# A change to a kernel

A Trainium2 kernel in raw Bass for eight cores. Each change is traced through the code before it is run; then its result is given, and at the end why.

## The inputs

From the reference program:

~~~python
D_MODEL = 2048
BATCH = 2
SEQ = 4096
DEPTH = 1
ATTN_WIDTH = D_MODEL // 2
ATTN_HEAD_DIM = 128
N_ATTN_HEADS = ATTN_WIDTH // ATTN_HEAD_DIM
SSM_WIDTH = D_MODEL - ATTN_WIDTH
SSM_HEAD_DIM = 64
N_SSM_HEADS = SSM_WIDTH // SSM_HEAD_DIM
N_SSM_GROUPS = 2
SSM_HEADS_PER_GROUP = N_SSM_HEADS // N_SSM_GROUPS
D_STATE = 128
SSM_CONV = 4
SSM_CHUNK = 256
SSM_CONV_CH = SSM_WIDTH + 2 * N_SSM_GROUPS * D_STATE
MOBA_BLOCK = 256
MOBA_TOPK = 3
MOBA_Q_CHUNK = 32
REL_BUCKETS = 32
REL_MAX_DIST = 128
FFN_DIM = 5632
FFN_CONV = 3
IN_COLS = 3 * ATTN_WIDTH + 2 * SSM_WIDTH + 2 * N_SSM_GROUPS * D_STATE + N_SSM_HEADS
EPS = 1e-6
def setup_inputs(seed: int = 0) -> dict:
    key = jax.random.key(seed)
    ks = jax.random.split(key, 24)
    f32 = jnp.float32
    nrm = lambda k, shape, sc: jax.random.normal(k, shape, f32) * sc
    dt0 = jnp.exp(jax.random.uniform(ks[10], (DEPTH, N_SSM_HEADS), f32)
                  * (math.log(0.1) - math.log(0.001)) + math.log(0.001))
    return {
        'x': nrm(ks[0], (BATCH, SEQ, D_MODEL), 1.0),
        'c': nrm(ks[1], (BATCH, D_MODEL), 1.0),
        'w_ada': nrm(ks[2], (DEPTH, D_MODEL, 6 * D_MODEL), 0.5 * D_MODEL ** -0.5),
        'b_ada': nrm(ks[3], (DEPTH, 6 * D_MODEL), 0.01),
        'norm_mix_g': 1.0 + nrm(ks[4], (DEPTH, D_MODEL), 0.05),
        'w_in': nrm(ks[5], (DEPTH, D_MODEL, IN_COLS), D_MODEL ** -0.5),
        'rel_bias': nrm(ks[6], (REL_BUCKETS, N_ATTN_HEADS), 0.2),
        'attn_norm_g': 1.0 + nrm(ks[7], (DEPTH, ATTN_WIDTH), 0.05),
        'conv_ssm_w': nrm(ks[8], (DEPTH, SSM_CONV, SSM_CONV_CH), SSM_CONV ** -0.5),
        'conv_ssm_b': nrm(ks[9], (DEPTH, SSM_CONV_CH), 0.01),
        'dt_bias': dt0 + jnp.log(-jnp.expm1(-dt0)),
        'a_log': jnp.log(jax.random.uniform(ks[11], (DEPTH, N_SSM_HEADS), f32, 1.0, 16.0)),
        'd_skip': 1.0 + nrm(ks[12], (DEPTH, N_SSM_HEADS), 0.1),
        'ssm_norm_g': 1.0 + nrm(ks[13], (DEPTH, SSM_WIDTH), 0.05),
        'w_out': nrm(ks[14], (DEPTH, ATTN_WIDTH + SSM_WIDTH, D_MODEL), (ATTN_WIDTH + SSM_WIDTH) ** -0.5),
        'norm_ffn_g': 1.0 + nrm(ks[15], (DEPTH, D_MODEL), 0.05),
        'w_up': nrm(ks[16], (DEPTH, D_MODEL, 2 * FFN_DIM), D_MODEL ** -0.5),
        'conv_ffn_w': nrm(ks[17], (DEPTH, FFN_CONV, 2 * FFN_DIM), FFN_CONV ** -0.5),
        'conv_ffn_b': nrm(ks[18], (DEPTH, 2 * FFN_DIM), 0.01),
        'w_down': nrm(ks[19], (DEPTH, FFN_DIM, D_MODEL), FFN_DIM ** -0.5),
        'final_norm_g': 1.0 + nrm(ks[20], (D_MODEL,), 0.05),
    }
~~~

## The kernel

This version passes the check below. Parts that the changes do not touch are left out, as marked.

~~~python
import numpy as np
import concourse.bass as bass
import concourse.mybir as mybir
from concourse.bass_utils import run_bass_kernel_spmd
F32 = mybir.dt.float32
BF16 = mybir.dt.bfloat16
AF = mybir.ActivationFunctionType
ALU = mybir.AluOpType
AX = mybir.AxisListType
D = 2048
NT = 32
OWN0 = 23
NOWN = 9
FFN = 5632
NCT = 44
EPS = 1e-6
# ... lines 17 to 23 left out
class Steps:
    def __init__(self, nc, label, names):
        self.sem = nc.alloc_semaphore(label)
        self.names = list(names)
        self.index = {k: i for i, k in enumerate(self.names)}
        assert len(self.index) == len(self.names), label
        self.given = 0
    def step(self, *name):
        assert self.names[self.given % len(self.names)] == name, (name, self.names[self.given % len(self.names)])
        self.given += 1
        return 1
    def at(self, name, i=0):
        return self.sem, i * len(self.names) + self.index[name] + 1
class Banks:
    def __init__(self, names, banks):
        self.names, self.banks = list(names), list(banks)
        self.index = {k: i for i, k in enumerate(self.names)}
    def at(self, name, i=0):
        return self.banks[(i * len(self.names) + self.index[name]) % len(self.banks)]
    def before(self, name, i=0):
        n = i * len(self.names) + self.index[name] - len(self.banks)
        return (self.names[n % len(self.names)], n // len(self.names)) if n >= 0 else None
class Loads:
    def __init__(self, nc, label, slots):
        self.sems = [nc.alloc_semaphore("%s%d" % (label, i)) for i in range(slots)]
        self.slots = slots
    def sem(self, n):
        return self.sems[n % self.slots]
    def landed(self, n):
        return self.sems[n % self.slots], 16 * (n // self.slots + 1)
class Plan:
    def __init__(self, nc, off, end):
        self.nc, self.off, self.end = nc, off, end
    def tile(self, name, cols, dtype):
        size = cols * (4 if dtype == F32 else 2)
        t = self.nc.alloc_sbuf_tensor_at(name, [128, cols], dtype, offset=self.off)
        self.off += (size + 31) // 32 * 32
        assert self.off <= self.end, (name, self.off)
        return t[:, :]
def build_nc():
    nc = bass.Bass("TRN2", target_bir_lowering=False)
    def din(name, shape):
        return nc.dram_tensor(name, list(shape), F32, kind="ExternalInput").ap()
    xl = din("xl", [4096, D])
    smalls = din("smalls", [128, 560])
    consts = din("consts", [128, 512])
    eall_d = din("eall", [16, 2048])
    w_ada = din("w_ada", [D, 6 * D])
    b_ada = din("b_ada", [1, 6 * D])
    vecs = din("vecs", [3, D])
    w_in = din("w_in", [D, IN_COLS])
# ... lines 75 to 98 stand in the diff
    c_arr = sm[:, 48:64]
    dtb = sm[:, 64:80]
    alog = sm[:, 80:96]
    dsk = sm[:, 96:112]
    rb31 = sm[:, 112:120]
    gcat = sm[:, 120:136]
    cw_ssm = sm[:, 136:184]
    cb_ssm = sm[:, 184:196]
# ... lines 107 to 112 stand in the diff
    mk5 = M.tile("mk5", 80, F32)
    ssq_a = M.tile("ssq_a", NOWN * 8, F32)
    ssq_s = M.tile("ssq_s", NOWN * 4, F32)
    junk = M.tile("junk", 256, BF16)
    stat = M.tile("stat", 16, F32)
    base0 = M.off
    fence = nc.alloc_semaphore("fence")
    def meet(e, n):
        e.drain().then_inc(fence, 1)
        e.wait_ge(fence, 5 * n)
    def bcast(src_row):
        return src_row.partition_broadcast(128)[:, 0, :]
    e32 = M.tile("e32", 2048, F32)
    M.off = base0
    NWA = 6
    M.off = base0 + 8192
    wA = [M.tile("wA%d" % i, 2048, F32) for i in range(NWA)]
    mrow = M.tile("mrow", 2048, F32)
    consts_in = nc.alloc_semaphore("consts_in")
# ... lines 132 to 134 left out
    wa_mm = nc.alloc_semaphore("wa_mm")
    brow_in = nc.alloc_semaphore("brow_in")
    mod_add = nc.alloc_semaphore("mod_add")
    modv_out = nc.alloc_semaphore("modv_out")
# ... lines 139 to 144 left out
        sp.dma_start(out=cst, in_=consts[:, :]).then_inc(consts_in, 16)
        sp.dma_start(out=sm, in_=smalls[:, :]).then_inc(consts_in, 16)
        sp.dma_start(out=e32[0:16, :], in_=eall_d[:, :]).then_inc(consts_in, 16)
# ... lines 148 to 154 left out
    def ada_act(act):
# ... lines 156 to 158 left out
        for m in range(6):
# ... lines 160 to 162 left out
            act.dma_start(out=modv[m:m + 1, :], in_=mrow[0:1, :]).then_inc(modv_out, 16)
    def ada_pe(pe):
        pe.wait_ge(*set_a.at(("silu",)))
        for m in range(6):
            for k in range(16):
                n = m * 16 + k
                pe.wait_ge(*wa_in.landed(n))
                for c in range(4):
                    if k == 0 and m > 0:
                        pe.wait_ge(mod_add, 4 * (m - 1) + c + 1)
                    mm = pe.matmul(PS[ACC[c]][0:1, :], sc_silu[:, k:k + 1], wA[n % NWA][:, c * 512:(c + 1) * 512], start=(k == 0), stop=(k == 15))
                mm.then_inc(wa_mm, 1)
    def ada_dve(dve):
        dve.wait_ge(consts_in, 48)
        dve.tensor_copy(out=ident16, in_=ident32).then_inc(set_v.sem, set_v.step("ident"))
        dve.tensor_copy(out=eall16[0:16, :], in_=e32[0:16, :]).then_inc(set_v.sem, set_v.step("eall"))
        dve.wait_ge(*set_a.at(("aexp",)))
        dve.tensor_scalar(out=a_neg, in0=a_neg, scalar1=-1.0, scalar2=None, op0=ALU.mult).then_inc(set_v.sem, set_v.step("aneg"))
# ... lines 181 to 187 left out
        for m in range(6):
            dve.wait_ge(brow_in, 16 * (m + 1))
            dve.wait_ge(wa_mm, 16 * (m + 1))
            for c in range(4):
                dve.tensor_tensor(out=mrow[0:1, c * 512:(c + 1) * 512], in0=PS[ACC[c]][0:1, :], in1=mrow[0:1, c * 512:(c + 1) * 512], op=ALU.add).then_inc(mod_add, 1)
    M.off = base0
# ... lines 194 to 202 left out
    mod_in = nc.alloc_semaphore("mod_in")
    gs_ready = nc.alloc_semaphore("gs_ready")
# ... lines 205 to 208 left out
    def norm_sp(sp):
        sp.dma_start(out=xt[0], in_=bcast(vecs[0:1, :])).then_inc(x_in.sem(0), 16)
        sp.dma_start(out=gs_m, in_=bcast(modv[1:2, :])).then_inc(mod_in, 16)
        sp.dma_start(out=sh_m, in_=bcast(modv[0:1, :])).then_inc(mod_in, 16)
        sp.dma_start(out=xt[1], in_=xl_t[0]).then_inc(x_in.sem(1), 16)
# ... lines 214 to 219 left out
    def norm_act(act):
        for t in range(NT):
            x = xt[(t + 1) % 2]
            act.wait_ge(*x_in.landed(t + 1))
            if t > 0:
                act.wait_ge(*nrm_v.at(("mean",), t - 1))
            act.activation(out=junkbig, in_=x, func=AF.Square, accum_out=stat[:, 0:1]).then_inc(nrm_a.sem, nrm_a.step("sq"))
            act.wait_ge(*nrm_v.at(("mean",), t))
            act.activation(out=stat[:, 1:2], in_=stat[:, 1:2], func=AF.Sqrt).then_inc(nrm_a.sem, nrm_a.step("sqrt"))
            act.wait_ge(*nrm_p.at(("T", 0), t))
            pv = PS[nrm_b.at(("T", 0), t)][:, :].bitcast(BF16).rearrange("p (k t) -> p k t", k=8)
            act.activation(out=hTv[:, 0:8, t * 128:(t + 1) * 128], in_=pv, func=AF.Copy).then_inc(nrm_a.sem, nrm_a.step("ev"))
    def norm_dve(dve):
        dve.wait_ge(*x_in.landed(0))
        dve.wait_ge(mod_in, 32)
        dve.scalar_tensor_tensor(out=gs_m, in0=gs_m, scalar=1.0, in1=xt[0], op0=ALU.add, op1=ALU.mult).then_inc(gs_ready, 1)
        dve.wait_ge(gs_ready, 1)
        for t in range(NT):
            x = xt[(t + 1) % 2]
            dve.wait_ge(*nrm_a.at(("sq",), t))
            if t > 0:
                dve.wait_ge(*nrm_v.at(("xg",), t - 1))
            dve.tensor_scalar(out=stat[:, 1:2], in0=stat[:, 0:1], scalar1=1.0 / D, scalar2=EPS, op0=ALU.mult, op1=ALU.add).then_inc(nrm_v.sem, nrm_v.step("mean"))
            dve.wait_ge(*nrm_a.at(("sqrt",), t))
            dve.reciprocal(out=stat[:, 1:2], in_=stat[:, 1:2]).then_inc(nrm_v.sem, nrm_v.step("rec"))
# ... lines 245 to 254 left out
            dve.tensor_copy(out=hTv[:, 8:16, t * 128:(t + 1) * 128], in_=pv).then_inc(nrm_v.sem, nrm_v.step("ev"))
    def norm_pe(pe):
        for t in range(NT):
            pe.wait_ge(*nrm_v.at(("h16",), t))
            for half in range(2):
# ... lines 260 to 263 left out
                for kk in range(8):
                    kc = half * 8 + kk
                    mm = pe.transpose(pv[:, kk, :], h16[t % 2][:, kc * 128:(kc + 1) * 128], ident16)
                mm.then_inc(nrm_p.sem, nrm_p.step("T", half))
    M.off = baseB
# ... lines 269 to 277 left out
    PT = [M.tile("PT%d" % i, 512, BF16) for i in range(2)]
# ... lines 279 to 292 left out
    pe_names = [("K", tc) for tc in range(8)] + [("V", tg) for tg in range(8)] + [("Q", ci) for ci in range(3)]
# ... lines 294 to 296 left out
    act_names = [("wv",)] + [("k", tc) for tc in range(8)] + [("q", ci) for ci in range(3)]
    dve_names = [("wk",), ("wq",)] + [("ks", tc) for tc in range(8)] + [("v", tg) for tg in range(8)] + [("q16", ci) for ci in range(3)]
# ... lines 299 to 344 left out
    def heads_pe(pe):
# ... lines 346 to 350 left out
        for h in range(8):
            pe.wait_ge(*hd_v.at(("wk",), h))
            for tc in range(8):
                ps = take(("K", tc), h)
                for kc in range(16):
                    mm = pe.matmul(ps[:, :], wkv[:, kc, :], hTv[:, kc, tc * 512:(tc + 1) * 512], start=(kc == 0), stop=(kc == 15))
                mm.then_inc(hd_p.sem, hd_p.step("K", tc))
            pe.wait_ge(*hd_a.at(("wv",), h))
            for tg in range(8):
                ps = take(("V", tg), h)
                for tt in range(4):
                    t = tg * 4 + tt
                    for kc in range(16):
                        mm = pe.matmul(ps[:, tt * 128:(tt + 1) * 128], hTv[:, kc, t * 128:(t + 1) * 128], wvv[:, kc, :], start=(kc == 0), stop=(kc == 15))
                mm.then_inc(hd_p.sem, hd_p.step("V", tg))
            pe.wait_ge(*hd_v.at(("wq",), h))
            for ci, (qt0, nq) in enumerate(CHUNKS):
                ps = take(("Q", ci), h)
                W = nq * 128
                for kc in range(16):
                    mm = pe.matmul(ps[:, 0:W], wqv[:, kc, :], hTv[:, kc, qt0 * 128:qt0 * 128 + W], start=(kc == 0), stop=(kc == 15))
# ... lines 372 to 383 left out
            for ci, (qt0, nq) in enumerate(CHUNKS):
                W = nq * 128
                c0 = (qt0 - OWN0) * 128
                def scores(kt):
                    ps = take(("S", ci, kt), h)
# ... lines 389 to 396 left out
                for kt in range(NKT[ci]):
# ... lines 398 to 402 left out
                    for j in range(nq):
                        qblk = (qt0 + j) // 2
                        if kb <= qblk:
                            mm = pe.matmul(PS[ACC[j]][:, 0:129], PT[sl][:, j * 128:(j + 1) * 128], Vv[:, kt, 0:129], start=(kt == 0), stop=(kt == 2 * qblk + 1))
                    mm.then_inc(hd_p.sem, hd_p.step("PV", ci, kt))
    def heads_act(act):
        for h in range(8):
# ... lines 410 to 416 left out
            for ci, (qt0, nq) in enumerate(CHUNKS):
                W = nq * 128
# ... lines 419 to 421 left out
            for ci, (qt0, nq) in enumerate(CHUNKS):
                W = nq * 128
# ... lines 424 to 444 left out
                    act.activation(out=junk[:, 0:128], in_=osb[n % 2], func=AF.Square, accum_out=ssq_a[:, qi * 8 + h:qi * 8 + h + 1]).then_inc(hd_a.sem, hd_a.step("sq", ci, j))
# ... lines 446 to 448 left out
    def heads_dve(dve):
        dve.memset(Vv[:, :, 128:130], 1.0).then_inc(ones_set, 1)
        for h in range(8):
# ... lines 452 to 465 left out
            for ci, (qt0, nq) in enumerate(CHUNKS):
                W = nq * 128
# ... lines 468 to 488 left out
            for ci, (qt0, nq) in enumerate(CHUNKS):
                W = nq * 128
# ... lines 491 to 507 left out
    M.off = baseB
    wst2 = M.tile("wst2", 2048, F32)
    M.off = baseB
# ... lines 511 to 514 left out
    M.off = baseB + 8192
# ... lines 516 to 552 left out
    pe_names, act_names, bank_names = [], [], []
    dve_names = [("w", i) for i in range(7)] + [("s0",)] + [("u0", u) for u in range(4)]
# ... lines 555 to 623 left out
    def ssd_pe(pe):
        for hg in range(4):
# ... lines 626 to 634 left out
            for what, tc, *more in ssd_walk():
                db = tc % 2
                if what == "MM":
                    for u in range(4 if tc >= 5 else 3):
                        ps = take(("M", tc, u))
                        for kc in range(16):
                            mm = pe.matmul(ps[:, :], wsrc[u][:, kc, :], hTv[:, kc, tc * 512:(tc + 1) * 512], start=(kc == 0), stop=(kc == 15))
                        mm.then_inc(sd_p.sem, sd_p.step("M", tc, u))
                elif what == "CV":
# ... lines 644 to 646 left out
                    ps = take(("X", tc, u))
                    pe.wait_ge(*sd_a.at(("s", tc, u), hg))
                    for tt in range(4):
                        if u < 2:
                            mm = pe.transpose(ps[:, tt * 128:(tt + 1) * 128], xhT[:, tt * 128:(tt + 1) * 128], ident32)
                        else:
                            mm = pe.transpose(ps[:, 0:256].bitcast(BF16)[:, tt * 128:(tt + 1) * 128], BT16[db][:, tt * 128:(tt + 1) * 128], ident16)
                    mm.then_inc(sd_p.sem, sd_p.step("X", tc, u))
                elif what == "Z":
                    for tt in range(4):
# ... lines 657 to 660 left out
                        for kc in range(16):
                            mm = pe.matmul(PS[7][:, lo:260], hTv[:, kc, t * 128:(t + 1) * 128], wzdv[:, kc, lo:260], start=(kc == 0), stop=(kc == 15))
# ... lines 663 to 670 left out
                elif what == "D":
                    for half in range(2):
                        ps = take(("D", tc, half))
# ... lines 674 to 676 left out
                        for c in range(2):
                            tt = 2 * half + c
                            mm = pe.matmul(ps[:, c * 256:(c + 1) * 256], Btok[db][:, tt * 128:(tt + 1) * 128], Xd[:, tt * 256:(tt + 1) * 256], start=True, stop=True)
                        mm.then_inc(sd_p.sem, sd_p.step("D", tc, half))
                else:
                    tt = more[0]
                    so = tt % 2
                    ps = take(("O", tc, tt))
# ... lines 685 to 689 left out
                    for r in range(4):
                        mm = pe.matmul(PS[4 + so][:, r * 128:(r + 1) * 128], lhsD4s[so][:, r * 128:(r + 1) * 128], tri, start=True, stop=True)
                    mm.then_inc(sd_p.sem, sd_p.step("L", tc, tt))
                    pe.wait_ge(*sd_v.at(("mt", tc, tt), hg))
                    for r in range(4):
                        mm = pe.matmul(PS[6][:, r * 64:(r + 1) * 64], MT4s[so][:, r * 128:(r + 1) * 128], xh16[db][:, tt * 256 + r * 64:tt * 256 + (r + 1) * 64], start=True, stop=True)
# ... lines 696 to 708 left out
                        act.activation(out=ubuf[u][:, 4:516], in_=PS[sd_b.at(("M", tc, u), hg)][:, :], func=AF.Copy).then_inc(sd_a.sem, sd_a.step("u", tc, u))
# ... lines 710 to 720 left out
                        act.activation(out=xh16[db].rearrange("p (t c) -> p t c", t=4)[:, :, u * 128:(u + 1) * 128], in_=PS[sd_b.at(("X", tc, u), hg)][:, :].rearrange("p (t c) -> p t c", t=4), func=AF.Copy).then_inc(sd_a.sem, sd_a.step("x", tc, u))
# ... lines 722 to 786 left out
                        dve.tensor_copy(out=Btok[db], in_=PS[sd_b.at(("X", tc, 2), hg)][:, 0:256].bitcast(BF16)).then_inc(sd_v.sem, sd_v.step("bt", tc))
# ... lines 788 to 815 left out
                        dve.tensor_tensor(out=S32, in0=S32, in1=PS[sd_b.at(("D", tc, tt // 2), hg)][:, c:c + 256], op=ALU.add).then_inc(sd_v.sem, sd_v.step("sa", tc, tt))
# ... lines 817 to 826 left out
                    dve.tensor_tensor(out=Gm, in0=pso[:, 256:384], in1=tri, op=ALU.mult).then_inc(sd_v.sem, sd_v.step("gm", tc, tt))
# ... lines 828 to 845 left out
    regH = regX + NCT * 512 * 4
    M.off = regH
# ... lines 848 to 850 left out
    M.off = regX
# ... lines 852 to 856 left out
    M.off = regR
# ... lines 858 to 888 left out
        sp.dma_start(out=gate_m, in_=bcast(modv[2:3, :])).then_inc(mod4_in, 16)
        sp.dma_start(out=xr, in_=bcast(vecs[1:2, :])).then_inc(mod4_in, 16)
        sp.dma_start(out=gs_f, in_=bcast(modv[4:5, :])).then_inc(mod4_in, 16)
        sp.dma_start(out=sh_f, in_=bcast(modv[3:4, :])).then_inc(mod4_in, 16)
# ... lines 893 to 916 left out
            act.activation(out=junkC, in_=xr, func=AF.Square, accum_out=st4[:, 0:1]).then_inc(mx_a.sem, mx_a.step("sq"))
            act.wait_ge(*mx_v.at(("mean",), qi))
            act.activation(out=st4[:, 1:2], in_=st4[:, 1:2], func=AF.Sqrt).then_inc(mx_a.sem, mx_a.step("sqrt"))
# ... lines 920 to 923 left out
    def mix_dve(dve):
# ... lines 925 to 930 left out
        for qi in range(NOWN):
# ... lines 932 to 939 left out
            dve.reciprocal(out=rs[:, 0:3], in_=rs[:, 0:3]).then_inc(mx_v.sem, mx_v.step("rec"))
# ... lines 941 to 951 left out
            for dc in range(4):
                dve.wait_ge(*mx_p.at(("O", dc), qi))
                dve.tensor_tensor(out=Y[:, dc * 512:(dc + 1) * 512], in0=PS[ACC[dc]][:, :], in1=gate_m[:, dc * 512:(dc + 1) * 512], op=ALU.mult).then_inc(mx_v.sem, mx_v.step("gm", dc))
            dve.wait_ge(*mx_v.at(("gm", 3), qi))
            dve.wait_ge(xr_in, 16 * (qi + 1))
            dve.tensor_tensor(out=xr, in0=xr, in1=Y, op=ALU.add).then_inc(mx_v.sem, mx_v.step("xa"))
            dve.wait_ge(*mx_a.at(("sq",), qi))
            dve.tensor_scalar(out=st4[:, 1:2], in0=st4[:, 0:1], scalar1=1.0 / D, scalar2=EPS, op0=ALU.mult, op1=ALU.add).then_inc(mx_v.sem, mx_v.step("mean"))
            dve.wait_ge(*mx_a.at(("sqrt",), qi))
            dve.reciprocal(out=st4[:, 1:2], in_=st4[:, 1:2]).then_inc(mx_v.sem, mx_v.step("rec2"))
            dve.wait_ge(*mx_v.at(("rec2",), qi))
            dve.tensor_tensor(out=st4[:, 1:2], in0=st4[:, 1:2], in1=vtile[:, t:t + 1], op=ALU.mult).then_inc(mx_v.sem, mx_v.step("val"))
# ... lines 964 to 966 left out
            dve.scalar_tensor_tensor(out=xr, in0=xr, scalar=st4[:, 1:2], in1=gs_f, op0=ALU.mult, op1=ALU.mult).then_inc(mx_v.sem, mx_v.step("xg"))
# ... lines 968 to 970 left out
            dve.scalar_tensor_tensor(out=h2_16, in0=sh_f, scalar=vtile[:, t:t + 1], in1=xr, op0=ALU.mult, op1=ALU.add).then_inc(mx_v.sem, mx_v.step("h2"))
# ... lines 972 to 974 left out
    def mix_pe(pe):
        def turn(name, src, qi):
            for half in range(2):
# ... lines 978 to 981 left out
                for kk in range(8):
                    kc = half * 8 + kk
                    mm = pe.transpose(pv[:, kk, :], src[:, kc * 128:(kc + 1) * 128], ident16)
                mm.then_inc(mx_p.sem, mx_p.step(name, half))
        pe.wait_ge(wo_a, 8)
        pe.wait_ge(wo_v, 8)
        for qi in range(NOWN):
# ... lines 989 to 992 left out
            for dc in range(4):
                if qi > 0:
                    pe.wait_ge(*mx_v.at(("gm", dc), qi - 1))
                for kc in range(16):
                    mm = pe.matmul(PS[ACC[dc]][:, :], mxTv[:, kc, :], wo16v[:, kc, dc * 512:(dc + 1) * 512], start=(kc == 0), stop=(kc == 15))
                mm.then_inc(mx_p.sem, mx_p.step("O", dc))
            pe.wait_ge(*mx_v.at(("h2",), qi))
            turn("HT", h2_16, qi)
    M.off = regX
    aT = M.tile("aT", NCT * 1024, BF16)
    aTv = aT.rearrange("p (c t) -> p c t", c=NCT)
    assert M.off == regH
    M.off = regR
# ... lines 1006 to 1010 left out
    up_c = nc.alloc_semaphore("up_c")
# ... lines 1012 to 1017 left out
        for ct in range(NCT):
# ... lines 1019 to 1026 left out
    def up_pool(pool):
        for ct in range(NCT):
            pool.wait_ge(*wu_in[1].landed(ct))
# ... lines 1030 to 1032 left out
    def up_act(act):
        for ct in range(NCT):
            act.wait_ge(*wu_in[0].landed(ct))
            if ct >= 2:
                act.wait_ge(*up_p.at(("U", 0, 2), ct - 2))
            act.activation(out=wu16[ct % 2][0], in_=wu32[ct % 2][0], func=AF.Copy).then_inc(up_a.sem, up_a.step("cg"))
            for gv in range(2):
                if ct > 0:
                    act.wait_ge(*up_v.at(("c", gv, 2), ct - 1))
                for part in range(3):
                    act.wait_ge(*up_p.at(("U", gv, part), ct))
                    ps = PS[up_b.at(("U", gv, part), ct)]
                    if part == 0:
                        act.activation(out=ub2[gv][:, 0:2], in_=ps[:, 126:128], func=AF.Copy).then_inc(up_a.sem, up_a.step("u", gv, part))
                    else:
                        lo = 2 + (part - 1) * 512
                        act.activation(out=ub2[gv][:, lo:lo + 512], in_=ps[:, :], func=AF.Copy).then_inc(up_a.sem, up_a.step("u", gv, part))
            act.wait_ge(*up_v.at(("c", 0, 2), ct))
            act.activation(out=cv2[0], in_=cv2[0], func=AF.Silu).then_inc(up_a.sem, up_a.step("si"))
    def up_dve(dve):
        for ct in range(NCT):
            for gv in range(2):
# ... lines 1055 to 1058 left out
                dve.tensor_scalar(out=cv2[gv], in0=ub2[gv][:, 2:1026], scalar1=cwf[:, i * 3 + 2:i * 3 + 3], scalar2=cbf[:, i:i + 1], op0=ALU.mult, op1=ALU.add).then_inc(up_v.sem, up_v.step("c", gv, 0))
                for jj in range(1, 3):
                    dve.wait_ge(*up_v.at(("c", gv, jj - 1), ct))
                    dve.scalar_tensor_tensor(out=cv2[gv], in0=ub2[gv][:, 2 - jj:1026 - jj], scalar=cwf[:, i * 3 + 2 - jj:i * 3 + 3 - jj], in1=cv2[gv], op0=ALU.mult, op1=ALU.add).then_inc(up_v.sem, up_v.step("c", gv, jj))
            dve.wait_ge(*up_a.at(("si",), ct))
            dve.wait_ge(*up_v.at(("c", 1, 2), ct))
            dve.tensor_tensor(out=aTv[:, ct, :], in0=cv2[0], in1=cv2[1], op=ALU.mult).then_inc(up_v.sem, up_v.step("m"))
    def up_pe(pe):
        for ct in range(NCT):
            for gv in range(2):
                if gv == 0:
                    pe.wait_ge(*up_a.at(("cg",), ct))
                else:
                    pe.wait_ge(up_c, ct + 1)
                wv = wu16[ct % 2][gv].rearrange("p (k c) -> p k c", k=16)
                for part, (lo, hi) in enumerate(PARTS):
                    was = up_b.before(("U", gv, part), ct)
                    if was:
                        pe.wait_ge(*up_a.at(("u",) + was[0][1:], was[1]))
                    ps = PS[up_b.at(("U", gv, part), ct)]
                    for kc in range(16):
# ... lines 1080 to 1215 stand in the diff
            ada_sp(sp)
            meet(sp, 1)
            norm_sp(sp)
            meet(sp, 2)
            heads_sp(sp)
            meet(sp, 3)
            ssd_sp(sp)
            meet(sp, 7)
            mix_sp(sp)
            meet(sp, 8)
# ... lines 1226 to 1233 stand in the diff
            meet(act, 1)
            norm_act(act)
            meet(act, 2)
            heads_act(act)
            meet(act, 3)
            ssd_act(act)
            meet(act, 7)
            mix_act(act)
            meet(act, 8)
# ... lines 1243 to 1250 stand in the diff
            meet(dve, 1)
            norm_dve(dve)
            meet(dve, 2)
            heads_dve(dve)
            meet(dve, 3)
            ssd_dve(dve)
            meet(dve, 7)
            mix_dve(dve)
            meet(dve, 8)
# ... lines 1260 to 1267 stand in the diff
                meet(pool, n)
# ... lines 1269 to 1276 stand in the diff
            meet(pe, 1)
            norm_pe(pe)
            meet(pe, 2)
            heads_pe(pe)
            meet(pe, 3)
            ssd_pe(pe)
            meet(pe, 7)
            mix_pe(pe)
            meet(pe, 8)
# ... lines 1286 to 1292 stand in the diff
    max_exact = 16
    nf = np.maximum(n, max_exact).astype(np.float32)
    large = max_exact + (np.log(nf / max_exact) / np.float32(np.log(128 / max_exact)) * (32 - max_exact)).astype(np.int32)
    large = np.minimum(large, 31)
    return np.where(n < max_exact, n, large)
_NC_CACHE = {}
def kernel(x, c, w_ada, b_ada, norm_mix_g, w_in, rel_bias, attn_norm_g, conv_ssm_w, conv_ssm_b,
           dt_bias, a_log, d_skip, ssm_norm_g, w_out, norm_ffn_g, w_up, conv_ffn_w, conv_ffn_b,
           w_down, final_norm_g):
    if "nc" not in _NC_CACHE:
        _NC_CACHE["nc"] = build_nc()
    nc = _NC_CACHE["nc"]
    in_maps = prep_inputs(x, c, w_ada, b_ada, norm_mix_g, w_in, rel_bias, attn_norm_g, conv_ssm_w, conv_ssm_b,
                          dt_bias, a_log, d_skip, ssm_norm_g, w_out, norm_ffn_g, w_up, conv_ffn_w, conv_ffn_b,
                          w_down, final_norm_g)
    res = run_bass_kernel_spmd(nc, in_maps, core_ids=list(range(8)))
    out = np.zeros((2, 4096, D), np.float32)
# ... lines 1310 to 1313 left out
def prep_inputs(x, c, w_ada, b_ada, norm_mix_g, w_in, rel_bias, attn_norm_g, conv_ssm_w, conv_ssm_b,
# ... lines 1315 to 1331 left out
    for oi, off in enumerate(OFFS):
        dist = off + qq - kk
        bk = rel_bucket_np(dist)
        for h in range(8):
            btiles[h, oi] = np.where(dist >= 0, rb[bk, h], f(NEG))
    sm_common = np.zeros((128, 560), f)
    sm_common[:, 64:80] = np.asarray(dt_bias, f)[0][None, :]
    sm_common[:, 80:96] = np.asarray(a_log, f)[0][None, :]
    sm_common[:, 96:112] = np.asarray(d_skip, f)[0][None, :]
    sm_common[:, 112:120] = rb[31][None, :]
    gc = np.concatenate([np.asarray(attn_norm_g, f)[0], np.asarray(ssm_norm_g, f)[0]])
    sm_common[:, 120:136] = gc.reshape(16, 128).T
    cw = np.asarray(conv_ssm_w, f)[0]
    sm_common[:, 136:184] = cw.reshape(4, 12, 128).transpose(2, 1, 0).reshape(128, 48)
    sm_common[:, 184:196] = np.asarray(conv_ssm_b, f)[0].reshape(12, 128).T
    cf = np.asarray(conv_ffn_w, f)[0]
    sm_common[:, 196:460] = cf.reshape(3, 88, 128).transpose(2, 1, 0).reshape(128, 264)
    sm_common[:, 460:548] = np.asarray(conv_ffn_b, f)[0].reshape(88, 128).T
    vecs = np.stack([np.asarray(norm_mix_g, f)[0], np.asarray(norm_ffn_g, f)[0], np.asarray(final_norm_g, f)])
    shared = {
        "consts": consts, "eall": eall, "w_ada": np.ascontiguousarray(np.asarray(w_ada, f)[0]),
# ... lines 1353 to 1359 stand in the diff
        b, j = core // 4, core % 4
        npad = (3 - j) * 1024
        xl = np.zeros((4096, D), f)
        xl[npad:] = x[b, :(j + 1) * 1024]
        sm = sm_common.copy()
        sm[:, 0:32] = (np.arange(32) * 128 >= npad).astype(f)[None, :]
        sm[:, 32:48] = np.where(np.arange(16) * 256 >= npad, f(0), f(-1e30))[None, :]
        sm[:, 48:64] = np.asarray(c, f)[b].reshape(128, 16)
        d = dict(shared)
        d["xl"] = xl
        d["smalls"] = sm
        in_maps.append(d)
    return in_maps
~~~

## The check

Each version is built for the chip and then run in the instruction-level simulator with its race detector on. The run must end, and the outputs must be finite and agree with the reference within bounds. A version can fail by a data race, a semaphore race, a deadlock, NaN or inf, wrong values, a read of memory that it has not written, or a refusal by the build. The simulator fills memory that was never written with NaN and refuses most reads of bytes that still belong to an earlier tile. The race detector takes semaphore waits and drains, with what follows from them, as order. Queue order serves between TensorE's matmuls and transposes, except in the row-tile case below; on another engine it does not order a compute instruction's write after an earlier compute instruction's read, whatever the distance. It also counts as data races, when nothing orders them, two engines on one PSUM bank and 32-partition quadrant, reads included; two matmuls from different row tiles of one tiling mode into one bank and quadrant; and two Pool instructions in which different Q7 cores both read or both write the same 16 partitions, the cores being counted from each operand's start partition. A wait on an engine's compute instruction covers its earlier compute instructions. Most reads of SBUF or PSUM bytes last written under another tensor's name are refused, padding included.

## Change 1, to the kernel above

~~~diff
--- before.py
+++ after.py
@@ -75,24 +75,23 @@
     btiles = din("btiles", [8, 5, 128, 512])
     w_out = din("w_out", [D, D])
     w_up = din("w_up", [D, 2 * FFN])
-    w_down = din("w_down", [FFN, D])
+    w_down = din("w_down", [88, 128, 1024])
     y_out = nc.dram_tensor("y", [1024, D], F32, kind="ExternalOutput").ap()
     modv = nc.dram_tensor("modv", [6, D], F32).ap()
     ymix = nc.dram_tensor("ymix", [NOWN * 128, D], F32).ap()
     xmid = nc.dram_tensor("xmid", [1024, D], F32).ap()
-    ffsc = nc.dram_tensor("ffsc", [1024, D], F32).ap()
     xl_t = xl.rearrange("(t p) d -> t p d", p=128)
     w_ada_v = w_ada.rearrange("(p k) n -> p k n", k=16)
     w_in_v = w_in.rearrange("(k p) n -> p k n", p=128)
     w_out_v = w_out.rearrange("(k p) n -> p k n", p=128)
     w_up_v = w_up.rearrange("(k p) n -> p k n", p=128)
-    w_down_v = w_down.rearrange("(c p) n -> p c n", p=128)
-    ffsc_v = ffsc.rearrange("(t p) d -> p t d", p=128)
     PS = [nc.alloc_psum_tensor("ps%d" % i, [128, 512], F32) for i in range(8)]
     ACC = [3, 4, 5, 6]
     M = Plan(nc, (nc.sbuf_base + 31) // 32 * 32, nc.sbuf_usable_end)
+    cst_off = M.off
     cst = M.tile("cst", 512, F32)
     ident32, tri, umat, ones32 = cst[:, 0:128], cst[:, 128:256], cst[:, 256:384], cst[:, 384:512]
+    sm_off = M.off
     sm = M.tile("sm", 560, F32)
     vtile = sm[:, 0:32]
     validneg = sm[:, 32:48]
@@ -107,6 +106,7 @@
     cwf = sm[:, 196:460]
     cbf = sm[:, 460:548]
     ident16 = M.tile("ident16", 128, BF16)
+    eall_off = M.off
     eall16 = M.tile("eall16", 2048, BF16)
     sc_silu = M.tile("sc_silu", 16, F32)
     a_neg = M.tile("a_neg", 16, F32)
@@ -1080,136 +1080,175 @@
                         mm = pe.matmul(ps[:, 0:hi - lo], wv[:, kc, :], h2Tv[:, kc, lo:hi], start=(kc == 0), stop=(kc == 15))
                     mm.then_inc(up_p.sem, up_p.step("U", gv, part))
     M.off = regH
-    wd32 = [M.tile("wd32%d" % i, NCT * 128, F32) for i in range(2)]
-    wd16 = [M.tile("wd16%d" % i, NCT * 128, BF16) for i in range(2)]
-    ffT = [M.tile("ffT%d" % i, 512, F32) for i in range(2)]
-    ftok = [M.tile("ftok%d" % i, 512, F32) for i in range(2)]
-    wd_in = Loads(nc, "wd_in", 2)
-    ff_out = Loads(nc, "ff_out", 2)
+    xf = M.tile("xf", 8 * 1536, F32)
+    xfv = xf.rearrange("p (t d) -> p t d", t=8)
+    NWD = 22
+    wd16 = [M.tile("wd16%d" % i, 1024, BF16) for i in range(NWD)]
+    stg_off = M.off
+    wd32 = [M.tile("wd32%d" % i, 1024, F32) for i in range(3)]
+    xm_ = [M.tile("xm%d" % i, 512, F32) for i in range(2)]
+    st2 = M.tile("st2", 48, F32)
+    M.off = stg_off
+    fng = M.tile("fng", 2048, F32)
+    M.off = eall_off
+    gch = [M.tile("gch%d" % i, 512, F32) for i in range(2)]
+    M.off = cst_off
+    x3b = M.tile("x3b", 512, F32)
+    M.off = sm_off
+    junkD = M.tile("junkD", 512, BF16)
+    x3 = [x3b, gch[0]]
+    ssum, smean, srec = st2[:, 32:33], st2[:, 33:34], st2[:, 34:35]
+    wd_in = Loads(nc, "wd_in", 3)
+    xm_in = Loads(nc, "xm_in", 2)
+    gch_in = Loads(nc, "gch_in", 2)
+    fng_in = nc.alloc_semaphore("fng_in")
+    y_done = nc.alloc_semaphore("y_done")
     dn_c = nc.alloc_semaphore("dn_c")
-    dn_p = Steps(nc, "dn_p", [("D", 0), ("T", 0), ("D", 1), ("T", 1)])
-    dn_a = Steps(nc, "dn_a", [("cd",), ("f", 0), ("f", 1)])
-    dn_v = Steps(nc, "dn_v", [("t", 0), ("f",), ("t", 1)])
-    dn_b = Banks([("D", 0), ("D", 1)], [0, 1, 2])
-    def cast_done(dt):
-        return dn_a.at(("cd",), dt // 2) if dt % 2 == 0 else (dn_c, dt // 2 + 1)
-    def ff_copied(n):
-        return dn_a.at(("f", n // 2 % 2), n // 4) if n % 2 == 0 else dn_v.at(("f",), n // 2)
+    dn_f = Steps(nc, "dn_f", [("fn", t) for t in range(8)])
+    pe_names = []
+    for dc in range(3):
+        pe_names += [("w", dc, i) for i in range(NWD - 1)] + [("b", dc, t) for t in range(8)]
+    pe_names += [("b", 3, t) for t in range(8)]
+    act_names, dve_names = [], []
+    for dc in range(3):
+        act_names += [("ev", dc, t) for t in (1, 3, 5, 7)] + [("sq", dc, t) for t in range(8)]
+        dve_names += [("ev", dc, t) for t in (0, 2, 4, 6)]
+        for t in range(8):
+            dve_names += ([("gm", dc, t)] if t % 2 else []) + [("a", dc, t)]
+    for t in range(8):
+        act_names += [("sq", 3, t), ("sqrt", t), ("y", t)]
+        dve_names += [("gm", 3, t), ("a", 3, t), ("sum", t), ("mean", t), ("rec", t), ("y", t)]
+    dn_p = Steps(nc, "dn_p", pe_names)
+    dn_a = Steps(nc, "dn_a", act_names)
+    dn_v = Steps(nc, "dn_v", dve_names)
+    def dn_load(sp, n):
+        if n >= 3:
+            sp.wait_ge(dn_c, n - 2)
+        sp.dma_start(out=wd32[n % 3], in_=w_down[n]).then_inc(wd_in.sem(n), 16)
     def down_sp(sp):
-        for dt in range(16):
-            if dt >= 2:
-                sp.wait_ge(*cast_done(dt - 2))
-            sp.dma_start(out=wd32[dt % 2].rearrange("p (c n) -> p c n", c=NCT), in_=w_down_v[:, :, dt * 128:(dt + 1) * 128]).then_inc(wd_in.sem(dt), 16)
+        for dc in range(2):
+            sp.dma_start(out=gch[dc], in_=bcast(modv[5:6, dc * 512:(dc + 1) * 512])).then_inc(gch_in.sem(dc), 16)
+        for n in range(4 * NWD):
+            dn_load(sp, n)
+            if n == 2 * NWD:
+                sp.wait_ge(*dn_v.at(("gm", 0, 7)))
+                sp.dma_start(out=gch[0], in_=bcast(modv[5:6, 1024:1536])).then_inc(gch_in.sem(2), 16)
+            if n == 3 * NWD:
+                sp.wait_ge(*dn_v.at(("gm", 1, 7)))
+                sp.dma_start(out=gch[1], in_=bcast(modv[5:6, 1536:2048])).then_inc(gch_in.sem(3), 16)
+        sp.wait_ge(dn_c, 4 * NWD)
+        sp.dma_start(out=fng, in_=bcast(vecs[2:3, :])).then_inc(fng_in, 16)
+        for t in range(8):
+            sp.wait_ge(*dn_v.at(("y", t)))
+            sp.dma_start(out=y_out[t * 128:(t + 1) * 128, 1536:2048], in_=x3[t % 2]).then_inc(y_done, 16)
+            sp.wait_ge(*dn_a.at(("y", t)))
+            sp.dma_start(out=y_out[t * 128:(t + 1) * 128, 0:1536], in_=xfv[:, t, :]).then_inc(y_done, 16)
+        sp.wait_ge(y_done, 16 * 16)
     def down_pool(pool):
-        for dt in range(1, 16, 2):
-            pool.wait_ge(*wd_in.landed(dt))
-            if dt >= 2:
-                pool.wait_ge(*dn_p.at(("D", 1), dt - 2))
-            pool.tensor_copy(out=wd16[1], in_=wd32[1]).then_inc(dn_c, 1)
+        for n in range(4 * NWD):
+            dc, i = n // NWD, n % NWD
+            pool.wait_ge(*wd_in.landed(n))
+            if dc > 0:
+                pool.wait_ge(*dn_p.at(("w", dc - 1, i) if i < NWD - 1 else ("b", dc - 1, 7)))
+            pool.tensor_copy(out=wd16[i], in_=wd32[n % 3]).then_inc(dn_c, 1)
+        pool.wait_ge(fng_in, 16)
+        for t in range(8):
+            pool.wait_ge(*dn_v.at(("a", 2, t)))
+            pool.wait_ge(*dn_a.at(("sq", 2, t)))
+            pool.tensor_tensor(out=xfv[:, t, :], in0=xfv[:, t, :], in1=fng[:, 0:1536], op=ALU.mult).then_inc(dn_f.sem, dn_f.step("fn", t))
+    def emptied_d(dc, t):
+        return (dn_a if t % 2 else dn_v).at(("ev", dc, t))
     def down_pe(pe):
-        for dt in range(16):
-            pe.wait_ge(*cast_done(dt))
-            wdv = wd16[dt % 2].rearrange("p (c n) -> p c n", c=NCT)
-            for half in range(2):
-                n = dt * 2 + half
-                if n >= 3:
-                    pe.wait_ge(*ff_copied(n - 3))
-                ps = PS[dn_b.at(("D", half), dt)]
-                for ct in range(NCT):
-                    mm = pe.matmul(ps[:, :], wdv[:, ct, :], aTv[:, ct, half * 512:(half + 1) * 512], start=(ct == 0), stop=(ct == NCT - 1))
-                mm.then_inc(dn_p.sem, dn_p.step("D", half))
-                pe.wait_ge(*ff_copied(n))
-                if n >= 4:
-                    pe.wait_ge(*dn_v.at(("t", (n - 4) % 2), (n - 4) // 2))
-                for tt in range(4):
-                    mm = pe.transpose(PS[ACC[n % 4]][:, tt * 128:(tt + 1) * 128], ffT[n % 2][:, tt * 128:(tt + 1) * 128], ident32)
-                mm.then_inc(dn_p.sem, dn_p.step("T", half))
+        def mac(t, ct, **flags):
+            return pe.matmul(PS[t][:, :], aTv[:, ct, t * 128:(t + 1) * 128], wd16[ct // 2][:, ct % 2 * 512:(ct % 2 + 1) * 512], **flags)
+        for dc in range(3):
+            for ct in range(NCT):
+                if ct % 2 == 0:
+                    pe.wait_ge(dn_c, dc * NWD + ct // 2 + 1)
+                for t in range(8):
+                    if dc > 0 and ct == 0:
+                        pe.wait_ge(*emptied_d(dc - 1, t))
+                    mm = mac(t, ct, start=(ct == 0), stop=(ct == NCT - 1))
+                    if ct == NCT - 1:
+                        mm.then_inc(dn_p.sem, dn_p.step("b", dc, t))
+                if ct % 2 == 1 and ct < NCT - 1:
+                    mm.then_inc(dn_p.sem, dn_p.step("w", dc, ct // 2))
+        for t in range(8):
+            pe.wait_ge(*emptied_d(2, t))
+            for ct in range(NCT):
+                if t == 0 and ct % 2 == 0:
+                    pe.wait_ge(dn_c, 3 * NWD + ct // 2 + 1)
+                mm = mac(t, ct, start=(ct == 0), stop=(ct == NCT - 1))
+            mm.then_inc(dn_p.sem, dn_p.step("b", 3, t))
     def down_act(act):
-        for dt in range(16):
-            if dt % 2 == 0:
-                act.wait_ge(*wd_in.landed(dt))
-                if dt >= 2:
-                    act.wait_ge(*dn_p.at(("D", 1), dt - 2))
-                act.activation(out=wd16[0], in_=wd32[0], func=AF.Copy).then_inc(dn_a.sem, dn_a.step("cd"))
-            for half in range(2):
-                n = dt * 2 + half
-                if half == 0:
-                    act.wait_ge(*dn_p.at(("D", 0), dt))
-                    if dt > 0:
-                        act.wait_ge(*dn_p.at(("T", 0), dt - 1))
-                    act.activation(out=ffT[0], in_=PS[dn_b.at(("D", 0), dt)][:, :], func=AF.Copy).then_inc(dn_a.sem, dn_a.step("f", dt % 2))
-                act.wait_ge(*dn_v.at(("t", half), dt))
-                act.dma_start(out=ffsc_v[:, half * 4:(half + 1) * 4, dt * 128:(dt + 1) * 128], in_=ftok[n % 2].rearrange("p (t d) -> p t d", t=4)).then_inc(ff_out.sem(n), 16)
-        act.wait_ge(*ff_out.landed(30))
-        act.wait_ge(*ff_out.landed(31))
+        def xm_load(n):
+            dc, t = n // 8, n % 8
+            if n >= 2:
+                act.wait_ge(*dn_v.at(("a", (n - 2) // 8, (n - 2) % 8)))
+            act.dma_start(out=xm_[n % 2], in_=xmid[t * 128:(t + 1) * 128, dc * 512:(dc + 1) * 512]).then_inc(xm_in.sem(n), 16)
+        xm_load(0)
+        xm_load(1)
+        for dc in range(3):
+            for t in (1, 3, 5, 7):
+                act.wait_ge(*dn_p.at(("b", dc, t)))
+                act.activation(out=xfv[:, t, dc * 512:(dc + 1) * 512], in_=PS[t][:, :], func=AF.Copy).then_inc(dn_a.sem, dn_a.step("ev", dc, t))
+            for t in range(8):
+                xm_load(dc * 8 + t + 2)
+                act.wait_ge(*dn_v.at(("a", dc, t)))
+                if dc > 0 or t > 0:
+                    act.wait_ge(*dn_a.at(("sq", dc, t - 1) if t > 0 else ("sq", dc - 1, 7)))
+                act.activation(out=junkD, in_=xfv[:, t, dc * 512:(dc + 1) * 512], func=AF.Square, accum_out=st2[:, t * 4 + dc:t * 4 + dc + 1]).then_inc(dn_a.sem, dn_a.step("sq", dc, t))
+        for t in range(8):
+            if t < 6:
+                xm_load(24 + t + 2)
+            act.wait_ge(*dn_v.at(("a", 3, t)))
+            act.wait_ge(*dn_a.at(("y", t - 1) if t > 0 else ("sq", 2, 7)))
+            act.activation(out=junkD, in_=x3[t % 2], func=AF.Square, accum_out=st2[:, t * 4 + 3:t * 4 + 4]).then_inc(dn_a.sem, dn_a.step("sq", 3, t))
+            act.wait_ge(*dn_v.at(("mean", t)))
+            act.activation(out=smean, in_=smean, func=AF.Sqrt).then_inc(dn_a.sem, dn_a.step("sqrt", t))
+            act.wait_ge(*dn_v.at(("rec", t)))
+            act.wait_ge(*dn_f.at(("fn", t)))
+            act.activation(out=xfv[:, t, :], in_=xfv[:, t, :], func=AF.Copy, scale=srec).then_inc(dn_a.sem, dn_a.step("y", t))
     def down_dve(dve):
-        for dt in range(16):
-            for half in range(2):
-                n = dt * 2 + half
-                if half == 1:
-                    dve.wait_ge(*dn_p.at(("D", 1), dt))
-                    if dt > 0:
-                        dve.wait_ge(*dn_p.at(("T", 1), dt - 1))
-                    dve.tensor_copy(out=ffT[1], in_=PS[dn_b.at(("D", 1), dt)][:, :]).then_inc(dn_v.sem, dn_v.step("f"))
-                dve.wait_ge(*dn_p.at(("T", half), dt))
-                if n >= 2:
-                    dve.wait_ge(*ff_out.landed(n - 2))
-                dve.tensor_copy(out=ftok[n % 2], in_=PS[ACC[n % 4]][:, :]).then_inc(dn_v.sem, dn_v.step("t", half))
-    M.off = regH
-    fft_ = [M.tile("fft%d" % i, 2048, F32) for i in range(2)]
-    xm_ = [M.tile("xm%d" % i, 2048, F32) for i in range(2)]
-    gate_f = M.tile("gate_f", 2048, F32)
-    fng = M.tile("fng", 2048, F32)
-    st2 = M.tile("st2", 16, F32)
-    mod7_in = nc.alloc_semaphore("mod7_in")
-    fin_in = Loads(nc, "fin_in", 2)
-    xm_in = Loads(nc, "xm_in", 2)
-    y_done = Loads(nc, "y_done", 2)
-    fn_g = nc.alloc_semaphore("fn_g")
-    fn_a = Steps(nc, "fn_a", [("sq",), ("sqrt",)])
-    fn_v = Steps(nc, "fn_v", [("xa",), ("mean",), ("rec",), ("y",)])
-    def fin_sp(sp):
-        sp.dma_start(out=gate_f, in_=bcast(modv[5:6, :])).then_inc(mod7_in, 16)
-        sp.dma_start(out=fng, in_=bcast(vecs[2:3, :])).then_inc(mod7_in, 16)
-        for tok in range(8):
-            if tok >= 2:
-                sp.wait_ge(*fn_a.at(("sq",), tok - 2))
-            sp.dma_start(out=fft_[tok % 2], in_=ffsc[tok * 128:(tok + 1) * 128, :]).then_inc(fin_in.sem(tok), 16)
-            if tok >= 2:
-                sp.wait_ge(*y_done.landed(tok - 2))
-            sp.dma_start(out=xm_[tok % 2], in_=xmid[tok * 128:(tok + 1) * 128, :]).then_inc(xm_in.sem(tok), 16)
-    def fin_pool(pool):
-        pool.wait_ge(mod7_in, 32)
-        for tok in range(8):
-            pool.wait_ge(*fin_in.landed(tok))
-            pool.tensor_tensor(out=fft_[tok % 2], in0=fft_[tok % 2], in1=gate_f, op=ALU.mult).then_inc(fn_g, 1)
-    def fin_dve(dve):
-        dve.wait_ge(mod7_in, 32)
-        for tok in range(8):
-            xm, ff = xm_[tok % 2], fft_[tok % 2]
-            dve.wait_ge(*xm_in.landed(tok))
-            dve.wait_ge(fn_g, tok + 1)
-            dve.tensor_tensor(out=xm, in0=xm, in1=ff, op=ALU.add).then_inc(fn_v.sem, fn_v.step("xa"))
-            dve.wait_ge(*fn_a.at(("sq",), tok))
-            if tok > 0:
-                dve.wait_ge(*fn_v.at(("y",), tok - 1))
-            dve.tensor_scalar(out=st2[:, 1:2], in0=st2[:, 0:1], scalar1=1.0 / D, scalar2=EPS, op0=ALU.mult, op1=ALU.add).then_inc(fn_v.sem, fn_v.step("mean"))
-            dve.wait_ge(*fn_a.at(("sqrt",), tok))
-            dve.reciprocal(out=st2[:, 1:2], in_=st2[:, 1:2]).then_inc(fn_v.sem, fn_v.step("rec"))
-            dve.wait_ge(*fn_v.at(("rec",), tok))
-            dve.scalar_tensor_tensor(out=xm, in0=xm, scalar=st2[:, 1:2], in1=fng, op0=ALU.mult, op1=ALU.mult).then_inc(fn_v.sem, fn_v.step("y"))
-    def fin_act(act):
-        for tok in range(8):
-            act.wait_ge(*fn_v.at(("xa",), tok))
-            if tok > 0:
-                act.wait_ge(*fn_v.at(("mean",), tok - 1))
-            act.activation(out=fft_[tok % 2], in_=xm_[tok % 2], func=AF.Square, accum_out=st2[:, 0:1]).then_inc(fn_a.sem, fn_a.step("sq"))
-            act.wait_ge(*fn_v.at(("mean",), tok))
-            act.activation(out=st2[:, 1:2], in_=st2[:, 1:2], func=AF.Sqrt).then_inc(fn_a.sem, fn_a.step("sqrt"))
-            act.wait_ge(*fn_v.at(("y",), tok))
-            act.dma_start(out=y_out[tok * 128:(tok + 1) * 128, :], in_=xm_[tok % 2]).then_inc(y_done.sem(tok), 16)
-        act.wait_ge(*y_done.landed(6))
-        act.wait_ge(*y_done.landed(7))
+        for dc in range(3):
+            g = gch[dc % 2]
+            dve.wait_ge(*gch_in.landed(dc))
+            for t in (0, 2, 4, 6):
+                dve.wait_ge(*dn_p.at(("b", dc, t)))
+                dve.tensor_tensor(out=xfv[:, t, dc * 512:(dc + 1) * 512], in0=PS[t][:, :], in1=g, op=ALU.mult).then_inc(dn_v.sem, dn_v.step("ev", dc, t))
+            for t in range(8):
+                n = dc * 8 + t
+                x = xfv[:, t, dc * 512:(dc + 1) * 512]
+                if t % 2:
+                    dve.wait_ge(*dn_a.at(("ev", dc, t)))
+                    dve.tensor_tensor(out=x, in0=x, in1=g, op=ALU.mult).then_inc(dn_v.sem, dn_v.step("gm", dc, t))
+                    dve.wait_ge(*dn_v.at(("gm", dc, t)))
+                else:
+                    dve.wait_ge(*dn_v.at(("ev", dc, t)))
+                dve.wait_ge(*xm_in.landed(n))
+                dve.tensor_tensor(out=x, in0=x, in1=xm_[n % 2], op=ALU.add).then_inc(dn_v.sem, dn_v.step("a", dc, t))
+        dve.wait_ge(*gch_in.landed(3))
+        for t in range(8):
+            n = 24 + t
+            x = x3[t % 2]
+            dve.wait_ge(*dn_p.at(("b", 3, t)))
+            if t >= 2:
+                dve.wait_ge(y_done, 16 * 2 * (t - 1))
+            dve.tensor_tensor(out=x, in0=PS[t][:, :], in1=gch[1], op=ALU.mult).then_inc(dn_v.sem, dn_v.step("gm", 3, t))
+            dve.wait_ge(*dn_v.at(("gm", 3, t)))
+            dve.wait_ge(*xm_in.landed(n))
+            dve.tensor_tensor(out=x, in0=x, in1=xm_[n % 2], op=ALU.add).then_inc(dn_v.sem, dn_v.step("a", 3, t))
+            dve.wait_ge(*dn_a.at(("sq", 3, t)))
+            dve.tensor_reduce(out=ssum, in_=st2[:, t * 4:t * 4 + 4], axis=AX.X, op=ALU.add).then_inc(dn_v.sem, dn_v.step("sum", t))
+            dve.wait_ge(*dn_v.at(("sum", t)))
+            dve.tensor_scalar(out=smean, in0=ssum, scalar1=1.0 / D, scalar2=EPS, op0=ALU.mult, op1=ALU.add).then_inc(dn_v.sem, dn_v.step("mean", t))
+            dve.wait_ge(*dn_a.at(("sqrt", t)))
+            if t > 0:
+                dve.wait_ge(*dn_a.at(("y", t - 1)))
+            dve.reciprocal(out=srec, in_=smean).then_inc(dn_v.sem, dn_v.step("rec", t))
+            dve.wait_ge(*dn_v.at(("rec", t)))
+            dve.wait_ge(fng_in, 16)
+            dve.scalar_tensor_tensor(out=x, in0=x, scalar=srec, in1=fng[:, 1536:2048], op0=ALU.mult, op1=ALU.mult).then_inc(dn_v.sem, dn_v.step("y", t))
     with nc.Block() as block:
         @block.sync
         def _(sp):
@@ -1226,8 +1265,6 @@
             up_sp(sp)
             meet(sp, 9)
             down_sp(sp)
-            meet(sp, 10)
-            fin_sp(sp)
         @block.scalar
         def _(act):
             ada_act(act)
@@ -1243,8 +1280,6 @@
             up_act(act)
             meet(act, 9)
             down_act(act)
-            meet(act, 10)
-            fin_act(act)
         @block.vector
         def _(dve):
             ada_dve(dve)
@@ -1260,8 +1295,6 @@
             up_dve(dve)
             meet(dve, 9)
             down_dve(dve)
-            meet(dve, 10)
-            fin_dve(dve)
         @block.gpsimd
         def _(pool):
             for n in range(1, 9):
@@ -1269,8 +1302,6 @@
             up_pool(pool)
             meet(pool, 9)
             down_pool(pool)
-            meet(pool, 10)
-            fin_pool(pool)
         @block.tensor
         def _(pe):
             ada_pe(pe)
@@ -1286,7 +1317,6 @@
             up_pe(pe)
             meet(pe, 9)
             down_pe(pe)
-            meet(pe, 10)
     return nc
 def rel_bucket_np(dist):
     n = np.maximum(dist, 0)
@@ -1353,7 +1383,7 @@
         "b_ada": np.ascontiguousarray(np.asarray(b_ada, f)), "vecs": vecs,
         "w_in": np.ascontiguousarray(np.asarray(w_in, f)[0]), "btiles": btiles,
         "w_out": np.ascontiguousarray(np.asarray(w_out, f)[0]), "w_up": np.ascontiguousarray(np.asarray(w_up, f)[0]),
-        "w_down": np.ascontiguousarray(np.asarray(w_down, f)[0]),
+        "w_down": np.ascontiguousarray(np.asarray(w_down, f)[0].reshape(22, 2, 128, 4, 512).transpose(3, 0, 2, 1, 4)).reshape(88, 128, 1024),
     }
     in_maps = []
     for core in range(8):
~~~

### Trace

1. The diff, in order.
 - `w_down` becomes `[88, 128, 1024]`. `ffsc` and its views go. `cst_off`, `sm_off` and `eall_off` record offsets.
 - The tiles at `regH` are replaced by `xf`, 22 `wd16`, 3 `wd32`, two `xm_` and `st2`. `fng` overlays `wd32`; `gch` overlays `eall16`, `x3b` overlays `cst`, `junkD` overlays `sm`.
 - Semaphores: `wd_in` (3 slots), `xm_in` and `gch_in` (2 each), and single `fng_in`, `y_done`, `dn_c`; step lists `dn_p`, `dn_a`, `dn_v`, `dn_f`.
 - The five `down_*` bodies are rewritten over all eight PSUM banks. The `fin_*` bodies and `meet(…, 10)` go.
 - The host permutes `w_down`.

2. Host layout. `reshape(22, 2, 128, 4, 512)` splits rows into i, s, p and columns into dc, n. `transpose(3, 0, 2, 1, 4)` gives dc, i, p, s, n, so block `dc*22+i` holds row `(2i+s)*128+p` at column `s*512+n`. The matmul reads `wd16[ct // 2][:, ct % 2 * 512:…]`, which has i=ct//2 and s=ct%2. At ct=43 this is slot 21, columns 512 to 1023. The indexing agrees. The stationary operand `aTv[:, ct, t*128:(t+1)*128]` puts tokens on output partitions, and 512 fp32 fill exactly one bank.

3. Space. `xf` 49152, `wd16` 45056, `wd32` 12288, `xm_` 4096 and `st2` 192 come to 110784 bytes above `regH`. `regH` is `regX` + 90112, but the definition of `regX` is left out, so no total can be formed. Overlays: `gch` takes 4096 of `eall16`'s 4096 bytes; `x3b` takes 2048 of `cst`'s 2048; `junkD` takes 1024 of `sm`'s 2240; `fng` takes 8192 of the 12288 from `stg_off`.

4. Are the overlays read under an old name? After `meet(…, 9)` nothing printed reads `cst`, `sm` or `eall16`; `ident32` was last used by the removed transposes. `gch` is filled by DMA before `dve.wait_ge(*gch_in.landed(dc))`, `x3b` is first written by `gm` at t=0, and `fng` is written by DMA before `fng_in`. All are read under their own names.

5. Weight ring. Load n waits `dn_c >= n-2`, so load 3 waits for cast 0 and load 87 waits for 85. Cast n at dc>0 waits `("w", dc-1, i)`, or `("b", dc-1, 7)` for i=21. PE issues w0 to w20 at ct=1,3,…,41 and then b0 to b7 at ct=43, which matches `pe_names`. `fng` is loaded only after `sp.wait_ge(dn_c, 4 * NWD)`, when all casts have read `wd32`. This ring holds.

6. PSUM. Bank t at dc=1, ct=0 waits `emptied_d(0, t)`: DVE for even t, ACT for odd. At ct=43 the readers wait for `b(dc, t)` while PE goes on to another bank. In the last chunk each bank waits `emptied_d(2, t)` and is read after `b(3, t)`. No two engines share a bank unordered.

7. Could ACT and DVE block each other? ACT's `xm_load(2)` waits `a(0,0)`, which needs `ev(0,0)` and xm 0, already issued. `xm_load(3)` waits `a(0,1)`, which needs ACT `ev(0,1)`, issued earlier. At the end of chunk 0, `xm_load(9)` waits `a(0,7)`; chunk 1 needs xm 8 first, already loaded. In the last loop t=5 issues load 31 after `a(3,5)`. SP's waits for `gm(0,7)` and `gm(1,7)` come after loads 44 and 66, so the casts those steps need have their data. No cycle appears.

8. Statistics and in-place data. `st2[:, t*4+dc]` is filled by four squares; `sum` waits `sq(3,t)`, which covers the earlier ACT squares. `smean` is rewritten after the wait on `rec`. `srec` is rewritten after ACT `y(t-1)`, and DVE's own read in `y(t-1)` is covered by the wait on `gm(3,t)`. Pool's `fn` waits `a(2,t)` and `sq(2,t)`, and ACT's scaled copy waits `fn`. A `[128,1]` scale pointer is legal on ScalarE. Names in `act_names` and `dve_names` match issue order.

9. `gch[0]` also serves as `x3[1]`. DVE's last `gch[0]` read as a gate is `gm(2,7)`, and DVE waits `dn_v.at(("gm", 2, 7))` before going on. The write at t=1 is therefore ordered after it.

10. Now the reuse of `x3`. SP runs, for each t: wait DVE `y(t)`, DMA `x3[t % 2]` with `y_done` +16; wait ACT `y(t)`, DMA `xfv[:, t, :]` with `y_done` +16. Nothing between these DMAs waits on `y_done`. DVE at t≥2 uses `dve.wait_ge(y_done, 16 * 2 * (t - 1))` before overwriting `x3[t % 2]`.

11. Is 32 at t=2 met only by the two DMAs of t=0? DVE reaches that wait after issuing its own `y(1)`; when `y(1)` completes SP can issue x3(1), and after ACT `y(1)` also xf(1). These need neither t=0 DMA to have landed. So 64 increments can be outstanding against a threshold of 32, and increments of xf(0) and x3(1) can stand in for some of x3(0)'s while x3(0) is still reading `x3b`.

12. Does queue order on SP close this? The Trainium skill's DMA page states that completion is not FIFO per issuing engine, and that two DMAs in flight sharing one semaphore can satisfy an intermediate wait before the earlier one has landed. Queue order closes nothing. The other waits on DVE (`b(3,2)`, `rec`, `dn_a` y(0)) say nothing of x3(0)'s completion, so `y_done` is the only guard on that write.

13. The same holds for t=3 to 7: at t=7 the threshold is 192 while DMAs of t=6 may already be counted in place of those of t=5. SP's closing `sp.wait_ge(y_done, 16 * 16)` takes the full total and is sound. Other shared-semaphore loads differ: `wd_in`, `xm_in` and `gch_in` issue a slot's next load only after its consumer saw the previous one land.

14. Weighing. Layout, rings, PSUM and step order hold; the `regX` total is unseen. The standing fault is the intermediate threshold on `y_done`, which increments of several unordered DMAs can meet. Its consequence is an unordered overwrite of `x3` in `gm(3,2)`, one instruction after the wait. The wait itself is met first, so a semaphore race is the likeliest first report, with a data race on `x3b` behind it.

Verdict before the run: it fails with a semaphore race (chance of passing: 14 in 100).

### Result

The version failed with a semaphore race.

~~~text
SemaphoreRace: DVE (I-13381) waits for semaphore $163 y_done >= 32, which can be met by SP (I-920) (incremented it to 16), SP (I-922) (incremented it to 32) and also by SP (I-924) (incremented it to 48), SP (I-926) (incremented it to 64): on hardware the wait may pass after either.
~~~

## Trying a fix

Steps 10 and 11 found this: `y_done >= 32` is DVE's wait at t=2, the increments to 16 and 32 are the stores of t=0, those to 48 and 64 the stores of t=1. The `x3` stores need a semaphore per slot, apart from the `xf` stores.

~~~diff
--- before.py
+++ after.py
@@ -1104,4 +1104,5 @@
     fng_in = nc.alloc_semaphore("fng_in")
     y_done = nc.alloc_semaphore("y_done")
+    x3_out = Loads(nc, "x3_out", 2)
     dn_c = nc.alloc_semaphore("dn_c")
     dn_f = Steps(nc, "dn_f", [("fn", t) for t in range(8)])
@@ -1141,8 +1142,10 @@
         for t in range(8):
             sp.wait_ge(*dn_v.at(("y", t)))
-            sp.dma_start(out=y_out[t * 128:(t + 1) * 128, 1536:2048], in_=x3[t % 2]).then_inc(y_done, 16)
+            sp.dma_start(out=y_out[t * 128:(t + 1) * 128, 1536:2048], in_=x3[t % 2]).then_inc(x3_out.sem(t), 16)
             sp.wait_ge(*dn_a.at(("y", t)))
             sp.dma_start(out=y_out[t * 128:(t + 1) * 128, 0:1536], in_=xfv[:, t, :]).then_inc(y_done, 16)
-        sp.wait_ge(y_done, 16 * 16)
+        sp.wait_ge(y_done, 16 * 8)
+        sp.wait_ge(*x3_out.landed(6))
+        sp.wait_ge(*x3_out.landed(7))
     def down_pool(pool):
         for n in range(4 * NWD):
@@ -1234,5 +1237,5 @@
             dve.wait_ge(*dn_p.at(("b", 3, t)))
             if t >= 2:
-                dve.wait_ge(y_done, 16 * 2 * (t - 1))
+                dve.wait_ge(*x3_out.landed(t - 2))
             dve.tensor_tensor(out=x, in0=PS[t][:, :], in1=gch[1], op=ALU.mult).then_inc(dn_v.sem, dn_v.step("gm", 3, t))
             dve.wait_ge(*dn_v.at(("gm", 3, t)))
~~~

Store t adds to its slot's semaphore only after DVE `y(t)`, which follows the wait for store t-2, so no later increment can stand in. The final waits take 128 on `y_done` and 64 on each slot, the full totals. No cycle is added: store t-2 needs only earlier steps. The change frees more semaphores than it and the patch take. A fault hidden after t=2 is possible, but the waits printed there hold. Chance of passing: 92 in 100.

The patched version passed the check.

The run confirms the cause and that the remaining waits are enough in the simulator; the patched version was not run on a chip. The patch cures the fault and adds no more order than the change intended. Every `y_done` wait is now the full total of 128, and `x3_out` has one store in flight per slot. Nothing of the change is given up, and no other place needs mending.

## Why change 1 failed

The deciding rule comes from the Trainium skill's DMA page: each DMA needs its own full count, and DMAs in flight together on one semaphore can make up an intermediate count between them. Before the change `y_done = Loads(nc, "y_done", 2)` kept one DMA in flight per slot.

A chip can be harmed: `gm` may overwrite `x3[0]` while its DMA still reads it, giving wrong output rows (not run).

The trace in hindsight. The forecast was right. Step 11 decided it, and step 12 correctly rejected SP queue order. Step 5 is wrong in one number: `dn_c >= 85` at load 87 covers casts 0 to 84, so the cast awaited is 84, the last reader of that slot, and 85 is only the count. The ring still holds.

Step 13's 192 at t=7 recounts as 16*2*6, and 224 may have been issued by then. The data race on `x3b` in step 14 was not reported, but it would follow from the same wait; the patched version lacks it, since `x3_out.landed(t - 2)` orders the write.

Step 3 left the space total open because the definition of `regX` is not printed; the patched version keeps these tiles and passed, so they fit. Its pass also bears out, in the simulator only, the overlays, weight ring and bank order of steps 4 to 9.

To carry over. When a change puts several DMAs on one counting semaphore, take each intermediate threshold and look for increments that it does not count. Each of them must be ordered after the wait, or after the increments that the wait counts; otherwise it can stand in for one of those. The full total leaves no such increment, and a semaphore per slot with one transfer in flight keeps the next one behind the wait.
